# A change to a kernel

A Trainium2 kernel in Tile for eight cores. Each change is traced through the code before it is run; then its result is given, and at the end why.

## The inputs

From the reference program:

~~~python
D_MODEL = 1024
BATCH = 1
SEQ = 128
DEPTH = 2
DEC_BATCH = 1
DEC_SEQ = 1024
PAST_LEN = 128
GRID_W = 64
N_MIXERS = 2
EXPAND = 2
D_INNER = EXPAND * D_MODEL
N_HEADS = 8
HEAD_DIM = D_INNER // (2 * N_HEADS)
V_DIM = 2 * HEAD_DIM
AXIS_DIM = HEAD_DIM // 2
ROPE_BASE = 10000.0
N_FOURIER_GROUPS = 8
FOURIER_GROUP_DIM = D_INNER // N_FOURIER_GROUPS
N_FOURIER_LAYERS = (DEPTH + 1) // 2
N_ATTN_LAYERS = DEPTH // 2
Q_BLOCK = 128
EPS = 1e-6
LAMBDA_STD = 0.1
kernel_name = 'hybrid_fnet_diffattn_dit_step'
_drawn_inputs = setup_float32
def setup_float32(seed: int = 0) -> dict:
    key = jax.random.key(0)
    ks = jax.random.split(key, 19)
    nrm = jax.random.normal
    f32 = jnp.float32
    return {
        'x_prompt': nrm(ks[0], (BATCH, SEQ, D_MODEL), f32),
        'x_sample': nrm(ks[1], (DEC_BATCH, DEC_SEQ, D_MODEL), f32),
        'cache_k': nrm(ks[2], (DEC_BATCH, N_ATTN_LAYERS, PAST_LEN, N_HEADS, 2 * HEAD_DIM), f32),
        'cache_v': nrm(ks[3], (DEC_BATCH, N_ATTN_LAYERS, PAST_LEN, N_HEADS, V_DIM), f32),
        'c': nrm(ks[4], (DEC_BATCH, D_MODEL), f32),
        'c_ctx': nrm(ks[5], (D_MODEL,), f32),
        'norm_g': 1.0 + 0.01 * nrm(ks[6], (DEPTH, D_MODEL), f32),
        'w_ada': 0.5 * D_MODEL ** -0.5 * nrm(ks[7], (DEPTH, D_MODEL, 3 * D_MODEL), f32),
        'b_ada': 0.01 * nrm(ks[8], (DEPTH, 3 * D_MODEL), f32),
        'w_in_fourier': D_MODEL ** -0.5 * nrm(ks[9], (N_FOURIER_LAYERS, D_MODEL, 2 * D_INNER), f32),
        'w_out_fourier': D_INNER ** -0.5 * nrm(ks[10], (N_FOURIER_LAYERS, D_INNER, D_MODEL), f32),
        'w_in_attn': D_MODEL ** -0.5 * nrm(ks[11], (N_ATTN_LAYERS, D_MODEL, 4 * D_INNER), f32),
        'w_out_attn': D_INNER ** -0.5 * nrm(ks[12], (N_ATTN_LAYERS, D_INNER, D_MODEL), f32),
        'lam_q1': LAMBDA_STD * nrm(ks[13], (N_ATTN_LAYERS, HEAD_DIM), f32),
        'lam_k1': LAMBDA_STD * nrm(ks[14], (N_ATTN_LAYERS, HEAD_DIM), f32),
        'lam_q2': LAMBDA_STD * nrm(ks[15], (N_ATTN_LAYERS, HEAD_DIM), f32),
        'lam_k2': LAMBDA_STD * nrm(ks[16], (N_ATTN_LAYERS, HEAD_DIM), f32),
        'subln_g': 1.0 + 0.01 * nrm(ks[17], (N_ATTN_LAYERS, V_DIM), f32),
        'final_norm_g': 1.0 + 0.01 * nrm(ks[18], (D_MODEL,), f32),
    }
def setup_float32(seed=0):
    import zlib
    import numpy as np
    out = dict(_drawn_inputs(seed))
    spreads = {}
    factors = {'cache_k': 7.531,
     'cache_v': 6.55,
     'norm_g': 5.907,
     'b_ada': 4.032,
     'lam_q1': 64.0,
     'lam_k1': 64.0,
     'lam_q2': 7.231,
     'lam_k2': 7.907,
     'subln_g': 63.831,
     'final_norm_g': 32.638}
    for name, (base, spread) in spreads.items():
        noise = np.random.default_rng([zlib.crc32(name.encode()), seed]).standard_normal(out[name].shape)
        drawn = base * np.exp(spread * noise) if base else spread * noise
        out[name] = __import__('jax').numpy.asarray(drawn.astype(out[name].dtype))
    for name, factor in factors.items():
        out[name] = (out[name] * factor).astype(out[name].dtype)
    return out
def setup_inputs():
    return {k: jnp.asarray(v).astype(jnp.bfloat16) for k, v in setup_float32(0).items()}
~~~

## The kernel

This version passes the check below.

~~~python
import math
import numpy as np
import concourse.bass as bass
from concourse import mybir
from concourse.replica_groups import PhysicalAddress, get_dma_mask_from_physical, logical_to_physical_core_id
G = [list(range(8))]
BF = mybir.dt.bfloat16
F16 = mybir.dt.float16
F32 = mybir.dt.float32
AF = mybir.ActivationFunctionType
OP = mybir.AluOpType
AX = mybir.AxisListType
EPS = 1e-6
LAM_INIT = 0.8 - 0.6 * math.exp(-0.3)
def input_shard_spec():
    eight = ("core_a", "core_b", "hbm")
    return {
        "w_ada": (None, None, eight),
        "cache_k": (None, None, None, eight, None),
        "cache_v": (None, None, None, eight, None),
    }
def _tables():
    c = np.arange(256)
    def cs(f, a, b, n):
        return f(2 * np.pi * ((a[:, None] * b[None, :]) % n) / n)
    kc = np.arange(129)
    cc = cs(np.cos, c, kc, 256)
    ss = cs(np.sin, c, kc, 256)
    tp = np.concatenate([cc, ss], 1) / 1024.0
    tm = np.concatenate([cc, -ss], 1) / 1024.0
    t = np.stack([tp, tm], 0).reshape(2, 2, 128, 258).transpose(2, 0, 1, 3)
    m = np.arange(512)
    n = np.arange(512)
    cn = cs(np.cos, m, n, 1024).reshape(4, 128, 512).transpose(1, 0, 2)
    sn = cs(np.sin, m, n, 1024).reshape(4, 128, 512).transpose(1, 0, 2)
    seq = np.stack([cn, sn], 1)
    mp = np.arange(128)
    sc = math.sqrt(1024.0 / 128.0)
    seqp = np.stack([cs(np.cos, mp, mp, 128) * sc, cs(np.sin, mp, mp, 128) * sc], 1)
    alt = ((-1.0) ** np.arange(514))[None, :]
    rows = np.repeat(np.arange(16), 64)
    cols = np.tile(np.arange(64), 16)
    inv = 10000.0 ** (-np.arange(0, 64, 2) / 64.0)
    ar, ac = rows[:, None] * inv, cols[:, None] * inv
    ang = np.concatenate([ar, ar, ac, ac], -1).T
    rope = np.stack([np.cos(ang), np.sin(ang)], 1)
    rot = np.zeros((128, 128))
    for a in (0, 64):
        for j in range(32):
            rot[a + 32 + j, a + j] = -1.0
            rot[a + j, a + 32 + j] = 1.0
    eye = np.eye(128)
    f16 = lambda x: np.ascontiguousarray(x).astype(np.float16)
    return dict(
        t=f16(t.reshape(128, -1)),
        seq=f16(seq.reshape(128, -1)),
        seqp=f16(seqp.reshape(128, -1)),
        alt=f16(alt),
        altc=f16(np.repeat(((-1.0) ** np.arange(128))[:, None], 2, 1)),
        rope=f16(rope.reshape(128, -1)),
        re=f16(np.concatenate([rot, eye], 1)),
    )
def kernel(tc, ins, outs):
    nc = tc.nc
    V, S, PE, PL, SP = nc.vector, nc.scalar, nc.tensor, nc.gpsimd, nc.sync
    T = {k: nc.inline_tensor(v, name="tab_" + k) for k, v in _tables().items()}
    from contextlib import ExitStack
    with ExitStack() as es:
        pool = es.enter_context(tc.sbuf_pool(name="main", bufs=1))
        p0g = tc.sbuf_pool(name="p0", bufs=1)
        p0 = p0g.__enter__()
        cst = p0.tile([128, 2, 8], BF, name="cst")
        wada = [p0.tile([128, 8, 384], BF, name=f"wada{l}") for l in range(2)]
        xs_ = ins["x_sample"][0].rearrange("(n t) c -> t n c", t=128)
        xt = p0.tile([128, 9, 1024], BF, name="xt")
        re = pool.tile([128, 256], F16, name="re")
        rows = p0.tile([74, 128], BF, name="rows")
        SP.dma_start(out=cst[:, 0, :], in_=ins["c_ctx"].rearrange("(p k) -> p k", k=8))
        S.dma_start(out=wada[0][:], in_=ins["w_ada"][0].rearrange("(p k) c -> p k c", k=8))
        SP.dma_start(out=cst[:, 1, :], in_=ins["c"][0].rearrange("(p k) -> p k", k=8))
        SP.dma_start(out=xt[:, 0:2, :], in_=xs_[:, 0:2, :])
        S.dma_start(out=re[:], in_=T["re"][:, :])
        S.dma_start(out=xt[:, 2:4, :], in_=xs_[:, 2:4, :])
        SP.dma_start(out=rows[0:16, :], in_=ins["norm_g"].rearrange("l (k p) -> (l k) p", p=128))
        SP.dma_start(out=rows[16:64, :], in_=ins["b_ada"].rearrange("l (k p) -> (l k) p", p=128))
        SP.dma_start(out=rows[64:72, :], in_=ins["final_norm_g"].rearrange("(k p) -> k p", p=128))
        SP.dma_start(out=rows[72:74, :], in_=ins["subln_g"][0].rearrange("(k p) -> k p", p=128))
        pid = SP.partition_id()
        wf = p0.tile([128, 8, 512], BF, name="wf")
        wfi = ins["w_in_fourier"][0].rearrange("(k p) c -> p k c", p=128)
        SP.dma_start(out=wf[:, :, 0:256], in_=wfi[:, :, bass.ds(pid * 256, 256)])
        warm = pool.tile([128, 1], F32, name="warm")
        V.memset(warm[:], 0.0)
        S.activation(warm[:], warm[:], AF.Exp)
        rot, eye = re[:, 0:128], re[:, 128:256]
        eyeb = pool.tile([128, 128], BF, name="eyeb")
        PL.tensor_copy(eyeb[:], eye)
        ones = pool.tile([128, 128], BF, name="ones")
        V.memset(ones[:], 1.0)
        epsb = pool.tile([128, 1], F32, name="epsb")
        V.memset(epsb[:], EPS)
        mhalf = pool.tile([128, 80], F32, name="mhalf")
        V.memset(mhalf[:], -0.5)
        ps1 = tc.psum_pool(name="ps1", bufs=8)
        psp = ps1.__enter__()
        def bank(dt=F32, shape=(128, 512)):
            return psp.tile(list(shape), dt, name="acc", tag="acc")
        def allgather(dst, src, stream=None, pat="R p f -> S p R f"):
            with tc.collective(replica_groups=G, shared_outs=[dst], sems=1, stream=stream) as cc:
                (r,) = cc.sems
                inc = cc.remote_dma_broadcast_einops(dst, src, remote_sem=r, repeat=pat)
                cc.wait_inc(r, inc, acquire=[dst])
        def alltoall(dst, src, stream=None, pat="R p S f -> S p R f"):
            with tc.collective(replica_groups=G, shared_outs=[dst], sems=1, stream=stream) as cc:
                (r,) = cc.sems
                inc = cc.remote_dma_broadcast_einops(dst, src, remote_sem=r, rearrange=pat)
                cc.wait_inc(r, inc, acquire=[dst])
        def gather(cc, sem, dst, src, emit):
            for arm in tc.SwitchCoreId([mybir.EngineType.Pool, mybir.EngineType.SP], n=128):
                me = arm.logical % 8
                phys = [logical_to_physical_core_id(arm.logical - me + p) for p in range(8)]
                to = PhysicalAddress.from_phys(phys[0])
                masks = [get_dma_mask_from_physical(p, phys[0]) for p in phys[1:]]
                if me:
                    cc.remote_dma(
                        dst[:, me], src, remote_sem=sem, pid=to.pnc, routing_id=to.rid, dma_engine_mask=masks[me - 1]
                    )
                else:
                    cc.wait_entry_barrier(synchronizes=[dst[:, 1:8]])
                    cc.wait_inc(sem, sum(m.bit_count() for m in masks), acquire=[dst[:, 1:8]])
                    emit()
        cth = p0.tile([128, 2, 8], F32, name="cth")
        chi = p0.tile([128, 8, 2], F16, name="chi")
        def ada(l):
            a_ps = bank(F32, (128, 6))
            for j in range(3):
                for k in range(8):
                    PE.matmul(
                        a_ps[:, 2 * j : 2 * j + 2], wada[l][:, k, j * 128 : (j + 1) * 128], chi[:, k, :],
                        start=(k == 0), stop=(k == 7),
                    )
            am = pool.tile([128, 6], F32, name=f"am{l}")
            V.tensor_scalar(am[:], a_ps[:], 0.5, None, OP.mult)
            aa = pool.tile([128, 8, 6], F32, name=f"aa{l}")
            allgather(aa[:], am[:])
            return aa
        def params(l, aa):
            m = pool.tile([128, 24, 2], F32, name=f"m{l}")
            V.tensor_tensor(
                m[:], aa[:].rearrange("p r (j c) -> p (r j) c", c=2),
                gT[:, 16 + 24 * l : 40 + 24 * l].unsqueeze(2).to_broadcast([128, 24, 2]), op=OP.add,
            )
            gn = pool.tile([128, 8, 2], F32, name=f"gn{l}")
            V.scalar_tensor_tensor(
                gn[:], m[:, 8:16, :], 1.0, gT[:, 8 * l : 8 * l + 8].unsqueeze(2).to_broadcast([128, 8, 2]),
                op0=OP.add, op1=OP.mult,
            )
            return m[:, 0:8, :], gn, m[:, 16:24, :]
        ss = pool.tile([128, 9], F32, name="ss")
        ms = pool.tile([128, 9], F32, name="ms")
        rvx = pool.tile([128, 9], F32, name="rvx")
        xnA = pool.tile([128, 5, 1024], F16, name="xnA", tag="gA")
        xnB = pool.tile([128, 4, 1024], F16, name="xnB", tag="gB")
        xn = [xnA[:, 0:2], xnA[:, 2:4], xnB[:, 0:2], xnB[:, 2:4], xnA[:, 4:5]]
        def normalize(g):
            stats(g)
            scale(g)
        def stats(g):
            t0, t1 = 2 * g, min(2 * g + 2, 9)
            for t in range(t0, t1):
                if t % 2 == 0:
                    sq = p0.tile([128, 1024], BF, name="sqa", tag="sqa", bufs=1)
                    S.activation(sq[:], xt[:, t, :], AF.Square, accum_out=ss[:, t : t + 1])
                else:
                    sq = p0.tile([128, 1024], BF, name="sqv", tag="sqv", bufs=1)
                    V.scalar_tensor_tensor(
                        sq[:], xt[:, t, :], 1.0, xt[:, t, :], op0=OP.mult, op1=OP.mult, accum_out=ss[:, t : t + 1]
                    )
            V.tensor_scalar(ms[:, t0:t1], ss[:, t0:t1], 1.0 / 1024, EPS, OP.mult, OP.add)
            PL.tensor_tensor(rvx[:, t0:t1], ms[:, t0:t1], mhalf[:, 0 : t1 - t0], op=OP.pow)
        def scale(g):
            for t in range(2 * g, min(2 * g + 2, 9)):
                V.tensor_scalar(xn[g][:, t - 2 * g, :], xt[:, t, :], rvx[:, t : t + 1], None, OP.mult)
        hAB = pool.tile([128, 2, 8, 512], F16, name="hAB", tag="hAB")
        hA, hB = hAB[:, 0], hAB[:, 1]
        hP = pool.tile([128, 8, 128], F16, name="hP", tag="hP", bufs=1)
        E = mybir.EngineType
        with tc.manual_schedule(engines={E.Activation, E.DVE}):
            S.activation(cth[:], cst[:], AF.Tanh, scale=0.5)
            V.scalar_tensor_tensor(chi[:].rearrange("p k c -> p c k"), cth[:], 1.0, cst[:], op0=OP.add, op1=OP.mult)
            aa0 = ada(0)
            stats(0)
            stats(1)
            scale(0)
            r_ps = bank(BF, (128, 74))
            PE.transpose(r_ps[:], rows[:], eyeb[0:74, 0:74])
            gT = pool.tile([128, 74], F32, name="gT")
            V.tensor_copy(gT[:], r_ps[:])
            par = [params(0, aa0)]
            scale(1)
        def hold(dst, after):
            PL.tensor_copy(dst, after)
        late = aa0[:, 7, 0:2]
        for a in (4, 6):
            hold(xt[:, a, 0:2], late)
            SP.dma_start(out=xt[:, a : a + 2, :], in_=xs_[:, a : a + 2, :])
        hold(wf[:, 0, 256:258], late)
        SP.dma_start(out=wf[:, :, 256:512], in_=wfi[:, :, bass.ds(pid * 256 + 2048, 256)])
        hold(xt[:, 8, 0:2], late)
        SP.dma_start(out=xt[:, 8, :], in_=ins["x_prompt"][0])
        tt = p0.tile([128, 2, 2, 258], F16, name="tt")
        hold(tt[:, 0, 0, 0:2], late)
        SP.dma_start(out=tt[:].rearrange("p a b c -> p (a b c)"), in_=T["t"][:, :])
        seq = p0.tile([128, 2, 4, 512], F16, name="seq")
        hold(seq[:, 0, 0, 0:2], late)
        SP.dma_start(out=seq[:].rearrange("p a b c -> p (a b c)"), in_=T["seq"][:, :])
        seqp = p0.tile([128, 2, 128], F16, name="seqp")
        hold(seqp[:, 0, 0:2], late)
        SP.dma_start(out=seqp[:].rearrange("p a b -> p (a b)"), in_=T["seqp"][:, :])
        alt = p0.tile([1, 514], F16, name="alt")
        hold(alt[:, 0:2], late[0:1])
        SP.dma_start(out=alt[:], in_=T["alt"][:, :])
        altc = p0.tile([128, 2], F16, name="altc")
        hold(altc[:, 0:2], late)
        SP.dma_start(out=altc[:], in_=T["altc"][:, :])
        hold(wada[1][:, 0, 0:2], late)
        SP.dma_start(out=wada[1][:], in_=ins["w_ada"][1].rearrange("(p k) c -> p k c", k=8))
        xa = p0.tile([80, 1024], BF, name="xa")
        xb = p0.tile([64, 1024], BF, name="xb")
        hold(xa[:, 0:2], late[0:80])
        SP.dma_start(out=xa[0:64, :], in_=ins["x_sample"][0][bass.ds(pid * 64, 64), :])
        SP.dma_start(out=xa[64:80, :], in_=ins["x_prompt"][0][bass.ds(pid * 16, 16), :])
        hold(xb[:, 0:2], late[0:64])
        for q in range(4):
            SP.dma_start(out=xb[16 * q : 16 * q + 16, :], in_=ins["x_sample"][0][bass.ds(pid * 16 + 512 + 128 * q, 16), :])
        wof = pool.tile([128, 16, 1024], BF, name="wof", tag="W32")
        for q in range(4):
            hold(wof[:, 4 * q, 0:2], late)
            SP.dma_start(out=wof[:, 4 * q : 4 * q + 4, :], in_=ins["w_out_fourier"][0].rearrange("(k p) c -> p k c", p=128)[:, 4 * q : 4 * q + 4, :])
        wa = pool.tile([128, 8, 4, 256], BF, name="wa", tag="W16")
        wai = ins["w_in_attn"][0].rearrange("(k p) c -> p k c", p=128)
        def load_wa(j, after):
            hold(wa[:, 0, j, 0:2], after)
            SP.dma_start(out=wa[:, :, j], in_=wai[:, :, bass.ds(pid * 256 + 2048 * j, 256)])
        rope = pool.tile([128, 2, 1024], F16, name="rope")
        hold(rope[:, 0, 0:2], late)
        SP.dma_start(out=rope[:].rearrange("p a b -> p (a b)"), in_=T["rope"][:, :])
        ck = pool.tile([128, 256], BF, name="ck")
        hold(ck[:, 0:2], late)
        SP.dma_start(out=ck[:], in_=ins["cache_k"][0, 0, :, 0, :])
        lamv = pool.tile([128, 4, 128], BF, name="lamv")
        hold(lamv[:, 0, 0:2], late)
        for j, nm in enumerate(("lam_q1", "lam_k1", "lam_q2", "lam_k2")):
            SP.dma_start(out=lamv[:, j, :], in_=ins[nm][0].partition_broadcast(128))
        subr = pool.tile([128, 256], BF, name="subr")
        hold(subr[:, 0:2], late)
        SP.dma_start(out=subr[:], in_=ins["subln_g"][0].partition_broadcast(128))
        def mod0(dst, k, src, cond, n):
            sh, gn, _ = par[0]
            if n == 1 or k % 2:
                S.activation(
                    dst[:, k, :], src, AF.Identity, scale=gn[:, k, cond : cond + 1], bias=sh[:, k, cond : cond + 1]
                )
            else:
                V.tensor_scalar(
                    dst[:, k, :], src, gn[:, k, cond : cond + 1], sh[:, k, cond : cond + 1], OP.mult, OP.add
                )
        def modulate0(dst, gs, cond):
            n = sum(2 if g < 4 else 1 for g in gs)
            for k in range(8):
                ps = bank(F16, (128, n, 128))
                for j in range(n):
                    PE.transpose(ps[:, j, :], xn[gs[j // 2]][:, j % 2, k * 128 : (k + 1) * 128], eye)
                mod0(dst, k, ps[:].rearrange("p a b -> p (a b)"), cond, n)
        def warm_pe(n, lhs, rhs, getb):
            ps = getb(F32, (128, 512))
            for _ in range(n):
                PE.matmul(ps[:, 0 : rhs.shape[-1]], lhs, rhs, start=True, stop=True)
        warm_pe(5, eyeb[:], xt[:, 2, 0:512], bank)
        modulate0(hA, (0, 1), 1)
        uT = p0.tile([128, 2, 512], F16, name="uT")
        uR = p0.tile([128, 2, 514], F16, name="uR")
        uP = p0.tile([128, 2, 128], F16, name="uP")
        gS = p0.tile([128, 2, 1024], F16, name="gS")
        gP = p0.tile([128, 2, 128], F16, name="gP")
        V.memset(uR[:, :, 0:1], 0.0)
        def silu2(dst, src, n, p):
            th = p.tile([128, 512], F16, name="th", tag="th", bufs=2)
            S.activation(th[:, :n], src, AF.Tanh, scale=0.5)
            V.scalar_tensor_tensor(dst, th[:, :n], 1.0, src, op0=OP.add, op1=OP.mult)
        def project0(ci, h):
            ps = bank()
            hh = (hA, hB)[h]
            for k in range(8):
                PE.matmul(ps[:], wf[:, k, ci * 128 : (ci + 1) * 128], hh[:, k, :], start=(k == 0), stop=(k == 7))
            if ci >= 2:
                silu2(gS[:, ci - 2, h * 512 : (h + 1) * 512], ps[:], 512, p0)
            elif h == 0:
                S.copy(uT[:, ci, :], ps[:])
            else:
                V.tensor_copy(uR[:, ci, 1:513], ps[:, ::-1])
        def project0p():
            psP = bank(F32, (128, 4, 128))
            for ci in range(4):
                for k in range(8):
                    PE.matmul(psP[:, ci, :], wf[:, k, ci * 128 : (ci + 1) * 128], hP[:, k, :], start=(k == 0), stop=(k == 7))
            V.tensor_copy(uP[:], psP[:, 0:2, :])
            silu2(gP[:].rearrange("p a b -> p (a b)"), psP[:, 2:4, :].rearrange("p a b -> p (a b)"), 256, p0)
        for ci in range(4):
            project0(ci, 0)
        normalize(2)
        normalize(3)
        modulate0(hB, (2, 3), 1)
        project0(0, 1)
        project0(1, 1)
        normalize(4)
        modulate0(hP, (4,), 0)
        project0p()
        x0T = pool.tile([128, 8, 144], F32, name="x0T")
        NT = (80, 64)
        OFF = (0, 80)
        def transpose_x0(h, src):
            n = NT[h]
            p2 = bank(BF, (128, 8, n))
            for k in range(8):
                PE.transpose(p2[:, k, :], src[:, k * 128 : (k + 1) * 128], eyeb[:n, :n])
            S.copy(x0T[:, :, OFF[h] : OFF[h] + n], p2[:])
        A = p0.tile([128, 4, 512], F16, name="A")
        def spread(dst, src, parts):
            sv = src.rearrange("p (a b) -> p a b", a=2)
            dv = dst.rearrange("p (a b) -> p a b", a=4)
            V.tensor_copy(dv[:parts, 0:4:2, :], sv[:parts, :, 0:128])
            S.copy(dv[:parts, 1:4:2, :], sv[:parts, :, 128:0:-1])
        def channel_dft():
            for i in range(4):
                ps = bank(F32, (128, 258))
                for ct in range(2):
                    PE.matmul(ps[:], uT[:, ct, 128 * i : 128 * i + 128], tt[:, 0, ct, :], start=(ct == 0), stop=False)
                for ct in range(2):
                    PE.matmul(ps[:], uR[:, ct, 128 * i : 128 * i + 128], tt[:, 1, ct, :], start=False, stop=(ct == 1))
                spread(A[:, i, :], ps[:], 128)
            ps = bank(F32, (1, 258))
            for ct in range(2):
                PE.matmul(ps[:], uR[:, ct, 512:513], tt[:, 0, ct, :], start=(ct == 0), stop=(ct == 1))
            spread(Am[:], ps[:], 1)
            ps = bank(F32, (128, 258))
            for ct in range(2):
                PE.matmul(ps[:], uP[:, ct, :], tt[:, 0, ct, :], start=(ct == 0), stop=(ct == 1))
            spread(AP_[:], ps[:], 128)
        Am = p0.tile([1, 512], F16, name="Am")
        AP_ = p0.tile([128, 512], F16, name="AP_")
        channel_dft()
        P1, P2, Q1, Q2 = bank(), bank(), bank(), bank()
        for b_, (ps, c0, cs_) in enumerate(((Q1, 256, 1), (P1, 0, 0), (Q2, 384, 1), (P2, 128, 0))):
            for i in range(4):
                PE.matmul(ps[:], A[:, i, c0 : c0 + 128], seq[:, cs_, i, :], start=(i == 0), stop=(cs_ == 1 and i == 3))
            if cs_ == 0:
                PE.matmul(ps[:], Am[:, c0 : c0 + 128], alt[:, 0:512], start=False, stop=True)
        pm = bank(F32, (128, 2))
        for j in range(2):
            for i in range(4):
                PE.matmul(pm[:, j : j + 1], A[:, i, 128 * j : 128 * j + 128], altc[:, 0:1], start=(i == 0), stop=False)
            PE.matmul(pm[:, j : j + 1], Am[:, 128 * j : 128 * j + 128], alt[:, 0:1], start=False, stop=True)
        fP, fQ = bank(F32, (128, 2, 128)), bank(F32, (128, 2, 128))
        for j in range(2):
            PE.matmul(fP[:, j, :], AP_[:, 128 * j : 128 * j + 128], seqp[:, 0, :], start=True, stop=True)
            PE.matmul(fQ[:, j, :], AP_[:, 256 + 128 * j : 384 + 128 * j], seqp[:, 1, :], start=True, stop=True)
        par.append(params(1, ada(1)))
        project0(2, 1)
        project0(3, 1)
        transpose_x0(0, xa)
        transpose_x0(1, xb)
        oA = p0.tile([128, 8, 2, 80], F16, name="oA")
        oB = p0.tile([128, 8, 2, 64], F16, name="oB")
        qs = p0.tile([128, 2, 512], F16, name="qs")
        qP = p0.tile([128, 2, 128], F16, name="qP")
        S.copy(qP[:], fQ[:])
        dP = p0.tile([128, 2, 128], F16, name="dP")
        V.tensor_tensor(dP[:, 0], fP[:, 0], qP[:, 0], op=OP.subtract)
        V.tensor_tensor(dP[:, 1], fP[:, 1], qP[:, 1], op=OP.add)
        for j in range(2):
            V.tensor_tensor(
                oA[:, :, j, 64:80], dP[:, j].rearrange("p (r t) -> p r t", r=8),
                gP[:, j].rearrange("p (r t) -> p r t", r=8), op=OP.mult,
            )
        S.copy(qs[:, 0], Q1[:])
        S.copy(qs[:, 1], Q2[:])
        d = p0.tile([128, 2, 512], F16, name="d")
        e = p0.tile([128, 2, 512], F16, name="e")
        for j, ps in enumerate((P1, P2)):
            V.tensor_tensor(d[:, j], ps[:], qs[:, j], op=(OP.subtract, OP.add)[j])
            V.tensor_tensor(
                oA[:, :, j, 0:64], d[:, j].rearrange("p (r t) -> p r t", r=8),
                gS[:, j, 0:512].rearrange("p (r t) -> p r t", r=8), op=OP.mult,
            )
        rA = p0.tile([128, 8, 160], F16, name="rA")
        alltoall(rA[:], oA[:].rearrange("p s j t -> p s (j t)"), "x")
        for j in (1, 0, 2):
            load_wa(j, rA[:, 7, 0:2])
        for j, ps in enumerate((P1, P2)):
            V.tensor_copy(e[:, j, 0:1], pm[:, j : j + 1])
            V.tensor_tensor(e[:, j, 1:512], ps[:, 511:0:-1], qs[:, j, 511:0:-1], op=(OP.add, OP.subtract)[j])
            V.tensor_tensor(
                oB[:, :, j, :].rearrange("p r (q t) -> p q r t", q=4), e[:, j].rearrange("p (q r t) -> p q r t", q=4, r=8),
                gS[:, j, 512:1024].rearrange("p (q r t) -> p q r t", q=4, r=8), op=OP.mult,
            )
        rB = p0.tile([128, 8, 128], F16, name="rB")
        alltoall(rB[:], oB[:].rearrange("p s j t -> p s (j t)"), "y")
        load_wa(3, rB[:, 7, 0:2])
        x1T = pool.tile([128, 8, 144], F32, name="x1T")
        x1g = [pool.tile([128, 8, 80], F32, name="x1gA"), pool.tile([128, 8, 64], F32, name="x1gB")]
        h1m = [pool.tile([128, 8, 80], F16, name="h1A"), pool.tile([128, 8, 64], F16, name="h1B")]
        h1g = [pool.tile([128, 2, 8, 4, 80], F16, name="hgA", tag="gA"), pool.tile([128, 8, 8, 64], F16, name="hgB", tag="gB")]
        sh1, gn1, gt1 = par[1]
        shb = pool.tile([128, 8, 80], F16, name="shb")
        PL.tensor_copy(shb[:, :, 0:64], sh1[:, :, 1:2].to_broadcast([128, 8, 64]))
        PL.tensor_copy(shb[:, :, 64:80], sh1[:, :, 0:1].to_broadcast([128, 8, 16]))
        SEG = {0: (0, 80, ((0, 64, 1), (64, 80, 0))), 1: (80, 64, ((0, 64, 1),)), 2: (80, 48, ((0, 48, 1),)), 3: (128, 16, ((0, 16, 1),))}
        def outproj(ch, ct, w, src, gate, xin, xout, sq, getbank):
            off, n, parts = SEG[ch]
            r = src[:].rearrange("p r (j t) -> p (r j) t", j=2)
            ps = getbank(F32, (128, n))
            for k in range(16):
                PE.matmul(ps[:], w[:, k, ct * 128 : (ct + 1) * 128], r[:, k, :], start=(k == 0), stop=(k == 15))
            for a, b, cond in parts:
                V.scalar_tensor_tensor(
                    xout[:, ct, off + a : off + b], ps[:, a:b], gate[:, ct, cond : cond + 1],
                    xin[:, ct, off + a : off + b], op0=OP.mult, op1=OP.add,
                )
            if sq is not None:
                S.activation(sq[:, ct, 0:n], xout[:, ct, off : off + n], AF.Square)
        def rstd(ch, sq, getbank, p):
            n = SEG[ch][1]
            st = getbank(F32, (80, 1))
            for k in range(8):
                PE.matmul(st[:n], sq[:, k, 0:n], ones[:, 0:1], start=(k == 0), stop=(k == 7))
            ms = p.tile([80, 1], F32, name="oms1", tag="oms1", bufs=2)
            S.activation(ms[:n], st[:n], AF.Sqrt, bias=epsb[:n], scale=1.0 / 1024)
            rv = p.tile([80, 1], F32, name="orv1", tag="orv1", bufs=2)
            V.reciprocal(rv[:n], ms[:n])
            return rv
        wsq = pool.tile([128, 1], F32, name="wsq")
        V.tensor_scalar(wsq[:], gS[:, 1, 1023:1024], 0.0, 1.0, OP.mult, OP.add)
        S.activation(wsq[:], wsq[:], AF.Sqrt)
        sqx = [pool.tile([128, 8, 80], BF, name=f"sqx{h}") for h in range(2)]
        def out0(h, cts):
            for ct in cts:
                outproj(h, ct, wof, (rA, rB)[h], par[0][2], x0T, x1T, sqx[h], bank)
        def scale0(h, cts):
            for ct in cts:
                for a, b, cond in SEG[h][2]:
                    S.activation(
                        x1g[h][:, ct, a:b], x1T[:, ct, OFF[h] + a : OFF[h] + b], AF.Copy, scale=gn1[:, ct, cond : cond + 1]
                    )
        def stat0(h):
            n = NT[h]
            bc = bank(F32, (128, n))
            for k in range(8):
                PE.matmul(bc[:], ones[:], sqx[h][:, k, 0:n], start=(k == 0), stop=(k == 7))
            rs = pool.tile([128, 80], F32, name="rs", tag="rs", bufs=2)
            S.activation(rs[:, :n], bc[:], AF.Sqrt, bias=epsb[:], scale=1.0 / 1024)
            rb = pool.tile([128, 80], F32, name="rb", tag="rb", bufs=2)
            V.reciprocal(rb[:, :n], rs[:, :n])
            return rb
        def norm0(h, rb):
            n = NT[h]
            for q in range(2):
                sl = slice(4 * q, 4 * q + 4)
                V.tensor_tensor(
                    h1m[h][:, sl], x1g[h][:, sl], rb[:, :n].unsqueeze(1).to_broadcast([128, 4, n]), op=OP.mult
                )
                V.tensor_tensor(h1m[h][:, sl], h1m[h][:, sl], shb[:, sl, 0:n], op=OP.add)
                if h == 0:
                    allgather(
                        h1g[0][:, q].rearrange("p r k t -> p r (k t)"), h1m[0][:, sl].rearrange("p k t -> p (k t)"),
                        ("x", None)[q],
                    )
            if h == 1:
                allgather(h1g[1][:].rearrange("p r k t -> p r (k t)"), h1m[1][:].rearrange("p k t -> p (k t)"), "y")
        E = mybir.EngineType
        with tc.manual_schedule(engines={E.PE, E.Activation, E.DVE}):
            for ct in range(8):
                out0(0, range(ct, ct + 1))
                if ct >= 1:
                    scale0(0, range(ct - 1, ct))
            out0(1, range(0, 1))
            rb = stat0(0)
            scale0(0, range(7, 8))
            norm0(0, rb)
            for ct in range(1, 8):
                out0(1, range(ct, ct + 1))
                scale0(1, range(ct - 1, ct))
            scale0(1, range(7, 8))
            rb = stat0(1)
            S.activation(wsq[:], rb[:, 0:1], AF.Exp, scale=0.0)
            norm0(1, rb)
        p0g.__exit__(None, None, None)
        p1 = es.enter_context(tc.sbuf_pool(name="p1", bufs=1, reuse_waits="tile"))
        getbank = [bank]
        def bank2(dt=F32, shape=(128, 512)):
            return getbank[0](dt, shape)
        vt = p1.tile([128, 9, 256], BF, name="vt")
        SP.dma_start(out=vt[:, 8, :], in_=ins["cache_v"][0, 0, :, 0, :])
        woa = pool.tile([128, 16, 1024], BF, name="woa", tag="W32")
        hAB = pool.tile([128, 2, 8, 512], F16, name="hAB1", tag="hAB")
        hA, hB = hAB[:, 0], hAB[:, 1]
        hP = pool.tile([128, 8, 128], F16, name="hP", tag="hP", bufs=1)
        def copyA(q, eng):
            for k in range(4 * q, 4 * q + 4):
                (S.copy if eng is S else eng.tensor_copy)(hA[:, k, :].rearrange("p (r t) -> p r t", r=8), tokA(k))
                (S.copy if eng is S else eng.tensor_copy)(hP[:, k, :].rearrange("p (r t) -> p r t", r=8), tokP(k))
        def copyB(k, eng):
            (S.copy if eng is S else eng.tensor_copy)(hB[:, k, :].rearrange("p (q r t) -> p q r t", q=4, r=8), tokB(k))
        def tokA(k):
            return h1g[0][:, k // 4, :, k % 4, 0:64]
        def tokP(k):
            return h1g[0][:, k // 4, :, k % 4, 64:80]
        def tokB(k):
            return h1g[1][:, :, k, :].rearrange("p r (q t) -> p q r t", t=16)
        kT = p1.tile([128, 2, 1152], F16, name="kT")
        qT = p1.tile([128, 2, 1024], F16, name="qT")
        kP = p1.tile([128, 2, 128], F16, name="kP")
        qPr = p1.tile([128, 2, 128], F16, name="qPr")
        vP = p1.tile([128, 256], BF, name="vP")
        sg = p1.tile([128, 9, 256], BF, name="sg")
        kvo = p1.tile([128, 512], BF, name="kvo")
        SC = 128.0 ** -0.5
        subs = p1.tile([128, 256], F32, name="subs")
        PL.tensor_scalar(subs[:], subr[:], 0.5 * (1.0 - LAM_INIT), None, OP.mult)
        ckh = p1.tile([128, 256], F16, name="ckh")
        V.tensor_copy(ckh[:], ck[:])
        ckp = bank2(F16, (128, 2, 128))
        for c in range(2):
            PE.transpose(ckp[:, c, :], ckh[:, c * 128 : (c + 1) * 128], eye)
        V.tensor_copy(kT[:, :, 1024:1152], ckp[:])
        pending = []
        def flush():
            while pending:
                pending.pop(0)()
        def project_qk(h, which, c, ps=None, ks=range(8)):
            src = (tokA, tokB)[h]
            dst = (qT, kT)[which]
            if ps is None:
                ps = bank2()
            for k in ks:
                PE.matmul(ps[:], wa[:, k, which, c * 128 : (c + 1) * 128], src(k), start=(k == 0), stop=(k == 7))
            if 7 not in ks:
                return ps
            raw = p1.tile([128, 512], F16, name="raw", tag="raw", bufs=3)
            S.activation(raw[:], ps[:], AF.Copy, scale=(SC if which == 0 else 1.0))
            sl = slice(h * 512, h * 512 + 512)
            xc = p1.tile([128, 512], F16, name="xc", tag="xc", bufs=3)
            xs = p1.tile([128, 512], F16, name="xs", tag="xs", bufs=3)
            V.tensor_tensor(xs[:], raw[:], rope[:, 1, sl], op=OP.mult)
            V.tensor_tensor(xc[:], raw[:], rope[:, 0, sl], op=OP.mult)
            flush()
            def finish():
                p2 = bank2()
                PE.matmul(p2[:], rot, xs[:], start=True, stop=True)
                V.tensor_tensor(dst[:, c, sl], p2[:], xc[:], op=OP.add)
            pending.append(finish)
        def project_vg(i, lhs):
            ps = bank2()
            for k in range(8):
                if k == 6:
                    flush()
                PE.matmul(ps[:], lhs(k), wa[:, k, 2:4, :].rearrange("p a b -> p (a b)"), start=(k == 0), stop=(k == 7))
            th = p1.tile([128, 256], F16, name="tg", tag="tg", bufs=2)
            S.activation(th[:], ps[:, 256:512], AF.Tanh, scale=0.5)
            if i == 8:
                V.tensor_copy(vP[:], ps[:, 0:256])
                V.tensor_copy(kvo[:, 256:512], ps[:, 0:256])
            else:
                V.tensor_copy(vt[:, i, :], ps[:, 0:256])
            s2 = p1.tile([128, 256], F16, name="s2", tag="s2", bufs=2)
            V.scalar_tensor_tensor(s2[:], th[:], 1.0, ps[:, 256:512], op0=OP.add, op1=OP.mult)
            PL.tensor_tensor(sg[:, i, :], s2[:], subs[:], op=OP.mult)
        lp = p1.tile([128, 2, 128], F32, name="lp")
        V.tensor_tensor(lp[:, 0], lamv[:, 0], lamv[:, 1], op=OP.mult)
        V.tensor_tensor(lp[:, 1], lamv[:, 2], lamv[:, 3], op=OP.mult)
        ls = pool.tile([128, 2], F32, name="ls")
        V.tensor_reduce(ls[:], lp[:], AX.X, OP.add)
        le = pool.tile([128, 2], F32, name="le")
        zb = p1.tile([128, 1], F32, name="zb")
        V.tensor_scalar(zb[:], wsq[:], 0.0, None, OP.mult)
        S.activation(le[:], ls[:], AF.Exp, bias=zb[:])
        nlam = pool.tile([128, 1], F32, name="nlam")
        V.tensor_tensor(nlam[:], le[:, 1:2], le[:, 0:1], op=OP.subtract)
        V.tensor_scalar(nlam[:], nlam[:], -LAM_INIT, None, OP.add)
        aoA = p1.tile([128, 8, 2, 80], BF, name="aoA")
        aoB = p1.tile([128, 8, 2, 48], BF, name="aoB")
        ao7 = p1.tile([128, 2, 128], BF, name="ao7")
        st_ = {}
        def region(i, c):
            if i == 8:
                return st_["ps8"][:, c, :]
            return sbig[c][:, 0:1152]
        def scores(i, c):
            if not 0 <= i <= 8:
                return
            if i == 8:
                if c == 0:
                    st_["ps8"] = bank2(F32, (128, 2, 128))
                PE.matmul(region(i, c), qPr[:, c, :], kP[:, c, :], start=True, stop=True)
            else:
                jobs = ((0, 512, 0), (512, 512, 512), (1024, 128, 1024))
                for a, n, ka in jobs:
                    PE.matmul(
                        region(i, c)[:, a : a + n], qT[:, c, i * 128 : (i + 1) * 128], kT[:, c, ka : ka + n],
                        start=True, stop=True,
                    )
            nm = p1.tile([128, 1], F32, name="nm", tag="nm", bufs=4)
            V.tensor_reduce(nm[:], region(i, c), AX.X, OP.max, negate=True)
            st_[("nm", i, c)] = nm
        def expo(i, c):
            if not 0 <= i <= 8:
                return
            w = 128 if i == 8 else 1152
            p = p1.tile([128, 1152], BF, name="p", tag="p", bufs=4)
            z = p1.tile([128, 1], F32, name="z", tag="z", bufs=6)
            S.activation(p[:, 0:w], region(i, c), AF.Exp, bias=st_.pop(("nm", i, c))[:], accum_out=z[:])
            st_[("p", i, c)] = (p, z)
        def diag(i, c):
            if not 0 <= i <= 8:
                return
            p, z = st_[("p", i, c)]
            r = p1.tile([128, 1], F32, name="r", tag="r", bufs=6)
            V.reciprocal(r[:], z[:])
            dg = p1.tile([128, 128], BF, name="dg", tag="dg", bufs=5)
            PL.tensor_scalar(dg[:], eyeb[:], r[:], 1.0 if c == 0 else nlam[:], OP.mult, OP.mult)
            st_[("d", i, c)] = (p, dg)
        def combine(i, part):
            if not 0 <= i <= 8:
                return
            nt = 1 if i == 8 else 9
            (p0_, d0), (p1_, d1) = st_[("d", i, 0)], st_[("d", i, 1)]
            if part == 0:
                st_[("a", i)] = p1.tile([128, 9, 128], BF, name="aT", tag="aT", bufs=2)
            aT = st_[("a", i)]
            a, b = 4 * part, min(4 * part + 4, nt)
            ps = bank2(F32, (128, 4, 128))
            for t in range(a, b):
                PE.matmul(ps[:, t - a, :], p0_[:, t * 128 : (t + 1) * 128], d0[:], start=True, stop=False)
                PE.matmul(ps[:, t - a, :], p1_[:, t * 128 : (t + 1) * 128], d1[:], start=False, stop=True)
            S.copy(aT[:, a:b, :], ps[:, 0 : b - a, :])
        def value(i, a=0, b=9):
            if not 0 <= i <= 8:
                return
            nt = 1 if i == 8 else 9
            aT = st_[("a", i)]
            if a == 0:
                st_[("o", i)] = bank2(F32, (128, 256))[:]
            o = st_[("o", i)]
            for t in range(a, min(b, nt)):
                PE.matmul(o, aT[:, t, :], vP[:] if i == 8 else vt[:, t, :], start=(t == 0), stop=(t == nt - 1))
        def head_out(i):
            if not 0 <= i <= 8:
                return
            o = st_.pop(("o", i))
            sq = p1.tile([128, 256], BF, name="osq", tag="osq", bufs=2)
            ss = p1.tile([128, 1], F32, name="oss", tag="oss", bufs=4)
            S.activation(sq[:], o, AF.Square, accum_out=ss[:])
            og = p1.tile([128, 256], BF, name="og", tag="og", bufs=3)
            V.tensor_tensor(og[:], o, sg[:, i, :], op=OP.mult)
            ms = p1.tile([128, 1], F32, name="oms", tag="oms", bufs=4)
            rv = p1.tile([128, 1], F32, name="orv", tag="orv", bufs=4)
            dr = p1.tile([128, 128], BF, name="dr", tag="dr", bufs=3)
            if i >= 6 and i != 8:
                S.activation(ms[:], ss[:], AF.Sqrt, bias=epsb[:], scale=1.0 / 256)
                V.reciprocal(rv[:], ms[:])
                V.tensor_scalar(dr[:], eyeb[:], rv[:], None, OP.mult)
            else:
                V.tensor_scalar(ms[:], ss[:], 1.0 / 256, EPS, OP.mult, OP.add)
                PL.tensor_tensor(rv[:], ms[:], mhalf[:, 0:1], op=OP.pow)
                PL.tensor_scalar(dr[:], eyeb[:], rv[:], None, OP.mult)
            st_[("g", i)] = og, dr
        def store(i):
            if not 0 <= i <= 8:
                return
            og, dr = st_.pop(("g", i))
            tp = bank2(F32, (128, 2, 128))
            for j in range(2):
                PE.matmul(tp[:, j, :], og[:, j * 128 : (j + 1) * 128], dr[:], start=True, stop=True)
            if i == 8:
                V.tensor_copy(aoA[:, :, :, 64:80], tp[:].rearrange("p j (r t) -> p r j t", r=8))
            elif i < 4:
                V.tensor_copy(aoA[:, 2 * i : 2 * i + 2, :, 0:64], tp[:].rearrange("p j (r t) -> p r j t", r=2))
            elif i == 7:
                V.tensor_copy(ao7[:], tp[:])
            else:
                q = i - 4
                V.tensor_copy(aoB[:, :, :, 16 * q : 16 * q + 16], tp[:].rearrange("p j (r t) -> p r j t", r=8))
        copyA(0, PL)
        early = [project_qk(0, w, c, None, range(4)) for w in (1, 0) for c in range(2)]
        for which in (1, 0):
            for c in range(2):
                project_qk(0, which, c, early.pop(0), range(4, 8))
        copyA(1, V)
        psP = bank2(F32, (128, 4, 128))
        for which in range(2):
            for c in range(2):
                for k in range(8):
                    PE.matmul(
                        psP[:, 2 * which + c, :], wa[:, k, which, c * 128 : (c + 1) * 128], tokP(k), start=(k == 0), stop=(k == 7),
                    )
        flush()
        S.activation(qPr[:], psP[:, 0:2, :], AF.Copy, scale=SC)
        V.tensor_copy(kP[:], psP[:, 2:4, :])
        for k in range(8):
            copyB(k, PL)
        project_vg(8, lambda k: hP[:, k, :])
        kpn = bank2(F16, (128, 256))
        for c in range(2):
            PE.transpose(kpn[:, c * 128 : (c + 1) * 128], kP[:, c, :], eye)
        V.tensor_copy(kvo[:, 0:256], kpn[:])
        for i in range(2):
            project_vg(i, lambda k, i=i: hA[:, k, i * 128 : (i + 1) * 128])
        for c in range(2):
            scores(8, c)
            expo(8, c)
            diag(8, c)
        for i in range(2, 4):
            project_vg(i, lambda k, i=i: hA[:, k, i * 128 : (i + 1) * 128])
        combine(8, 0)
        value(8)
        head_out(8)
        for c in range(2):
            project_qk(1, 1, c)
        project_vg(4, lambda k: hB[:, k, 0:128])
        store(8)
        flush()
        kvg = pool.tile([128, 8, 512], BF, name="kvg", tag="gA")
        allgather(kvg[:], kvo[:])
        SP.dma_start(out=outs[2][0, 0], in_=kvg[:, :, 0:256])
        SP.dma_start(out=outs[3][0, 0], in_=kvg[:, :, 256:512])
        for q in range(4):
            hold(woa[:, 4 * q, 0:2], kvg[:, 7, 510:512])
            SP.dma_start(out=woa[:, 4 * q : 4 * q + 4, :], in_=ins["w_out_attn"][0].rearrange("(k p) c -> p k c", p=128)[:, 4 * q : 4 * q + 4, :])
        woh = p1.tile([128, 2, 1024], BF, name="woh")
        hold(woh[:, 0, 0:2], kvg[:, 7, 510:512])
        SP.dma_start(
            out=woh[:], in_=ins["w_out_attn"][0].rearrange("(k p) c -> p k c", p=128)[:, bass.ds(pid * 2, 2), :]
        )
        ps1.__exit__(None, None, None)
        ps2g = tc.psum_pool(name="ps2", bufs=1, reuse_waits="tile")
        ps2 = ps2g.__enter__()
        getbank[0] = lambda dt, shape: ps2.tile(list(shape), dt, name="b2", tag="b2", bufs=2)
        sbig = [ps2.tile([128, 1536], F32, name=f"s{c}") for c in range(2)]
        scores(0, 0)
        scores(0, 1)
        expo(0, 0)
        diag(0, 0)
        expo(0, 1)
        scores(1, 0)
        for i in range(1, 3):
            project_vg(4 + i, lambda k, i=i: hB[:, k, i * 128 : (i + 1) * 128])
        for c in range(2):
            project_qk(1, 0, c)
        project_vg(7, lambda k: hB[:, k, 384:512])
        ar = [p1.tile([128, 8, 2 * SEG[c][1]], BF, name=f"ar{c}") for c in (0, 2)]
        ao = [aoA, aoB]
        pout = p1.tile([128, 8, 8, 16], F16, name="pout")
        rec = p1.tile([128, 8, 128], F16, name="rec")
        x2T = p1.tile([128, 8, 144], F32, name="x2T")
        sq2 = [p1.tile([128, 8, NT[h]], BF, name=f"sq2{h}") for h in range(2)]
        xf = [p1.tile([128, 8, NT[h]], BF, name=f"xf{h}") for h in range(2)]
        yg = [pool.tile([NT[h], 8, 1024], BF, name=f"yg{h}", tag=("W16", "hAB")[h]) for h in range(2)]
        def exchange(z):
            alltoall(ar[z][:], ao[z][:].rearrange("p s j t -> p s (j t)"), "xy"[z])
        def project_out(cts, gb=None):
            for ct in cts:
                outproj(0, ct, woa, ar[0], gt1, x1T, x2T, None, gb or bank2)
        def square_out(cts):
            for ct in cts:
                S.activation(sq2[0][:, ct, :], x2T[:, ct, 0:80], AF.Square)
                S.activation(xf[0][:, ct, :], x2T[:, ct, 0:80], AF.Copy, scale=gT[:, 64 + ct : 65 + ct])
        def project_partial():
            for q in range(2):
                ps = bank2(F32, (128, 4, 128))
                for c in range(4):
                    ct = 4 * q + c
                    for j in range(2):
                        PE.matmul(
                            ps[:, c, :], woh[:, j, ct * 128 : (ct + 1) * 128], ao7[:, j, :], start=(j == 0), stop=(j == 1)
                        )
                o, i = pout[:, :, 4 * q : 4 * q + 4, :], ps[:].rearrange("p c (s t) -> p s c t", s=8)
                if q == 0:
                    V.tensor_copy(o, i)
                else:
                    S.copy(o, i)
            alltoall(rec[:], pout[:].rearrange("p s c t -> p s (c t)"), "x")
        def sum_partial():
            ps = bank2(F32, (128, 8, 16))
            for r in range(8):
                PE.matmul(ps[:].rearrange("p c t -> p (c t)"), eye, rec[:, r, :], start=(r == 0), stop=(r == 7))
            evict(ps, slice(0, 8), 48, 16)
        def evict(ps, cs_, t0, n):
            nc_ = cs_.stop - cs_.start
            tm = p1.tile([128, nc_, n], F32, name="tm", tag=f"tm{n}", bufs=2)
            V.tensor_tensor(tm[:], ps[:], gt1[:, cs_, 1:2].to_broadcast([128, nc_, n]), op=OP.mult)
            sl = slice(80 + t0, 80 + t0 + n)
            V.tensor_tensor(x2T[:, cs_, sl], tm[:], x1T[:, cs_, sl], op=OP.add)
            S.activation(sq2[1][:, cs_, t0 : t0 + n], x2T[:, cs_, sl], AF.Square)
            V.tensor_tensor(
                xf[1][:, cs_, t0 : t0 + n], x2T[:, cs_, sl],
                gT[:, 64 + cs_.start : 64 + cs_.stop].unsqueeze(2).to_broadcast([128, nc_, n]), op=OP.mult,
            )
        def project_out_small(q):
            r = ar[1][:].rearrange("p r (j t) -> p (r j) t", j=2)
            ps = bank2(F32, (128, 2, 48))
            for c in range(2):
                ct = 2 * q + c
                for k in range(16):
                    PE.matmul(ps[:, c, :], woa[:, k, ct * 128 : (ct + 1) * 128], r[:, k, :], start=(k == 0), stop=(k == 15))
            return ps
        def evict_small(q, ps):
            sl = slice(80, 128)
            for c in range(2):
                ct = 2 * q + c
                V.scalar_tensor_tensor(
                    x2T[:, ct, sl], ps[:, c, :], gt1[:, ct, 1:2], x1T[:, ct, sl], op0=OP.mult, op1=OP.add
                )
            S.activation(sq2[1][:, 2 * q : 2 * q + 2, 0:48], x2T[:, 2 * q : 2 * q + 2, sl], AF.Square)
            for ct in (2 * q, 2 * q + 1):
                S.activation(xf[1][:, ct, 0:48], x2T[:, ct, sl], AF.Copy, scale=gT[:, 64 + ct : 65 + ct])
        def final_transpose(h, ks):
            n = NT[h]
            if ks[0] == 0:
                st_[("tp", h)] = [bank2(BF, (80, n, 128)) for n in (5, 3)]
            for k in ks:
                PE.transpose(st_[("tp", h)][k // 5][:n, k % 5, :], xf[h][:, k, :], eyeb[:])
        def final(h, cc, rv):
            n = NT[h]
            tp = st_.pop(("tp", h))
            y = p1.tile([n, 1024], BF, name=f"y{h}")
            V.tensor_scalar(y[:, 0:640], tp[0][:n].rearrange("p a b -> p (a b)"), rv[:n], None, OP.mult)
            S.activation(y[:, 640:1024], tp[1][:n].rearrange("p a b -> p (a b)"), AF.Copy, scale=rv[:n])
            def emit():
                for src, rs in ((y[:].unsqueeze(1), slice(0, 1)), (yg[h][:, 1:8], slice(1, 8))):
                    if h == 0:
                        SP.dma_start(
                            out=outs[1][0][0:512].rearrange("(r t) c -> t r c", t=64)[:, rs], in_=src[0:64]
                        )
                        SP.dma_start(out=outs[0][0].rearrange("(r t) c -> t r c", t=16)[:, rs], in_=src[64:80])
                    else:
                        for q in range(4):
                            SP.dma_start(
                                out=outs[1][0][512 + 128 * q : 640 + 128 * q].rearrange("(r t) c -> t r c", t=16)[:, rs],
                                in_=src[16 * q : 16 * q + 16],
                            )
            gather(cc, cc.sems[h], yg[h][:], y[:], emit)
        def warm_sqrt():
            w = p1.tile([128, 1], F32, name="wsq2")
            V.tensor_scalar(w[:], st_[("p", 7, 1)][1][:], 0.0, 1.0, OP.mult, OP.add)
            S.activation(w[:], w[:], AF.Sqrt)
        E = mybir.EngineType
        with tc.manual_schedule(engines={E.PE, E.Activation, E.DVE, E.Pool}):
            for i in range(7):
                diag(i, 1)
                store(i - 2)
                head_out(i - 1)
                scores(i + 1, 1)
                expo(i + 1, 0)
                diag(i + 1, 0)
                if i == 5:
                    exchange(0)
                combine(i, 0)
                combine(i, 1)
                if i < 6:
                    scores(i + 2, 0)
                    combine(i, 2)
                    expo(i + 1, 1)
                else:
                    expo(7, 1)
                    project_out((0,), lambda dt, shape: sbig[0][:, 0:80])
                    combine(i, 2)
                    diag(7, 1)
                    warm_sqrt()
                    project_out((1,), lambda dt, shape: sbig[0][:, 512:592])
                value(i)
            store(5)
            head_out(6)
            ps2g.__exit__(None, None, None)
            ps3 = es.enter_context(tc.psum_pool(name="ps3", bufs=1, reuse_waits="tile"))
            for q in range(8):
                ps3.tile([128, 512], F32, name=f"c{q}", tag=f"c{q}")
            ring = [0, 2, 3, 4, 5, 6, 7, 1]
            def bank3(dt, shape):
                ring.append(ring.pop(0))
                return ps3.tile(list(shape), dt, name=f"c{ring[-1]}", tag=f"c{ring[-1]}")
            getbank[0] = bank3
            for part in range(3):
                combine(7, part)
            project_out((2,))
            store(6)
            exchange(1)
            project_out((3,))
            square_out(range(0, 2))
            value(7)
            head_out(7)
            square_out(range(2, 4))
            project_out((4, 5))
            store(7)
            square_out((4, 5))
            project_out((6, 7))
            square_out((6, 7))
            final_transpose(0, range(0, 6))
            project_partial()
            with tc.collective(replica_groups=G, shared_outs=[yg[0][:], yg[1][:]], sems=2) as cc:
                final_transpose(0, range(6, 8))
                final(0, cc, rstd(0, sq2[0], bank2, p1))
                evict_small(0, project_out_small(0))
                evict_small(1, project_out_small(1))
                sum_partial()
                evict_small(2, project_out_small(2))
                evict_small(3, project_out_small(3))
                final_transpose(1, range(0, 6))
                rv = rstd(1, sq2[1], bank2, p1)
                final_transpose(1, range(6, 8))
                final(1, cc, rv)
~~~

## The check

Each version is built for the chip and then run in the instruction-level simulator with its race detector on. The run must end, and the outputs must be finite and agree with the reference within bounds. A version can fail by a data race, a semaphore race, a deadlock, NaN or inf, wrong values, a read of memory that it has not written, or a refusal by the build. The simulator fills memory that was never written with NaN and refuses most reads of bytes that still belong to an earlier tile. Tile gives a tile its slot at its first write; tiles of one tag take their slots in the order in which the code first writes them, while other ready work may be reordered; a deadlock over slots is found when the kernel is built.

## Change 1, to the kernel above

~~~diff
--- before.py
+++ after.py
@@ -832,23 +832,23 @@
         def final(h, cc, rv):
             n = NT[h]
             tp = st_.pop(("tp", h))
-            y = p1.tile([n, 1024], BF, name=f"y{h}")
+            y = p1.tile([n, 1024], BF, name="y0")[:] if h == 0 else yg[1][:, 0]
             V.tensor_scalar(y[:, 0:640], tp[0][:n].rearrange("p a b -> p (a b)"), rv[:n], None, OP.mult)
             S.activation(y[:, 640:1024], tp[1][:n].rearrange("p a b -> p (a b)"), AF.Copy, scale=rv[:n])
             def emit():
-                for src, rs in ((y[:].unsqueeze(1), slice(0, 1)), (yg[h][:, 1:8], slice(1, 8))):
-                    if h == 0:
+                if h == 0:
+                    for src, rs in ((y.unsqueeze(1), slice(0, 1)), (yg[0][:, 1:8], slice(1, 8))):
                         SP.dma_start(
                             out=outs[1][0][0:512].rearrange("(r t) c -> t r c", t=64)[:, rs], in_=src[0:64]
                         )
                         SP.dma_start(out=outs[0][0].rearrange("(r t) c -> t r c", t=16)[:, rs], in_=src[64:80])
-                    else:
-                        for q in range(4):
-                            SP.dma_start(
-                                out=outs[1][0][512 + 128 * q : 640 + 128 * q].rearrange("(r t) c -> t r c", t=16)[:, rs],
-                                in_=src[16 * q : 16 * q + 16],
-                            )
-            gather(cc, cc.sems[h], yg[h][:], y[:], emit)
+                else:
+                    for q in range(4):
+                        SP.dma_start(
+                            out=outs[1][0][512 + 128 * q : 640 + 128 * q].rearrange("(r t) c -> t r c", t=16),
+                            in_=yg[1][16 * q : 16 * q + 16],
+                        )
+            gather(cc, cc.sems[h], yg[h][:], y, emit)
         def warm_sqrt():
             w = p1.tile([128, 1], F32, name="wsq2")
             V.tensor_scalar(w[:], st_[("p", 7, 1)][1][:], 0.0, 1.0, OP.mult, OP.add)
~~~

### Trace

1. The diff, in order.
 - `y = ... if h == 0 else yg[1][:, 0]`: for h=1 the private tile `y1` in `p1` (64 partitions, 2048 bytes each) goes. The result is built in slot 0 of `yg[1]`, shape [64, 8, 1024] BF, pool tag `hAB`. For h=0, `y` becomes an AP of tile `y0`.
 - `emit`, h=0: same two sources and the same four DMAs, with `y.unsqueeze(1)`.
 - `emit`, h=1: eight DMAs (two sources by four q) become four, each reading `yg[1][16 * q : 16 * q + 16]`, all eight slots.
 - `gather(cc, cc.sems[h], yg[h][:], y, emit)`: the source on h=1 now lies in the same tile as the destination.
 - No PSUM bank and no semaphore changes.

2. Shapes and indexing. `yg[1][:, 0]` drops one dimension: [64, 1024]. `y[:, 0:640]` is [64, 640]. The source `tp[0][:n]` is [64, 5, 128], flattened to 640, so the sizes agree. `y[:, 640:1024]` is 384 columns against 3 x 128 = 384. For h=0, `y` is [80, 1024] and `y.unsqueeze(1)` is [80, 1, 1024]. `src[0:64]` goes to the 64-row sample output and `src[64:80]` to the 16-row prompt output, both with `rs` = 0:1. These match.

3. Output rows for h=1. At q=0 the destination is rows 512..639, viewed as t=16, r=8, c=1024, and the source is partitions 0..15 with 8 x 1024 elements. At q=1 it is rows 640..767 from partitions 16..31; at q=3, rows 896..1023 from partitions 48..63. Row 512 + 128q + 16r + t comes from partition 16q + t, slot r. Before, r=0 came from `y` and r=1..7 from slots 1..7. Slot 0 now holds what `y` held on core 0, so the row map is unchanged. Four DMAs write disjoint row blocks. No output element is named twice.

4. Who fills each slot on core 0? Slot 0 occupies bytes 0..2047 of each partition of `yg[1]`, and is written by `V.tensor_scalar` (bytes 0..1279) and `S.activation` (bytes 1280..2047). Slots 1..7, bytes 2048..16383, come from the peers: core me writes `dst[:, me]`. At me=1 that is bytes 2048..4095, at me=4 bytes 8192..10239, at me=7 bytes 14336..16383. No peer writes slot 0, because `if me:` excludes me=0. All bytes read by the new DMA have a writer, and no remote write overlaps a local one.

5. Is the local half waited for? The merged DMA reads a region with three sources of order: the Vector write, the Activation write, and `cc.wait_inc(sem, ..., acquire=[dst[:, 1:8]])`. The first two are ordinary writes of a tile, traced under `yg[1]` before `emit` reads the same tile, so they give ordinary read-after-write dependencies. The third stands before `emit()` in the me=0 arm and covers exactly slots 1..7. Slot 0 is outside the acquire and needs none, since its writers are local. The wait count, the sum of the masks' bits, is unchanged: the same seven peers send one DMA each.

6. What of cores 1..7? There the source is local `yg[1]` slot 0 and the destination is slot me of core 0. At me=1 the source is bytes 0..2047 and the destination starts at byte 2048; even if the destination were treated as local it would not touch the source. Slot 0 is written by Vector and Activation and then read by the remote DMA, the same chain that `y1` had. Core 0 writes nothing to its peers, so nothing can overwrite a source in flight, and no later line writes `yg[1]`.

7. Can the write to slot 0 hit bytes still in use? `yg[1]` takes tag `hAB` in `pool` with one slot, previously `hAB1`. Readers of `hAB1` are the projections: `project_vg(7, ...)` on columns 384..511 of `hB` is the last. `project_qk` takes `tokA` and `tokB`, which read `h1g`, not `hAB`. All these matmuls stand before the `manual_schedule` block with `final`. The tile must wait for their release whether the collective or Vector claims it. The collective already names `yg[1][:]` in `shared_outs` and thus needed that release in the passing version.

8. Does that add a cycle? The Vector write to slot 0 waits for the matmuls that read `hAB1`, long finished, plus `rstd(1, ...)` and the transposes. Nothing among those waits on `sems[1]`. The entry barrier for core 0 is `wait_entry_barrier(synchronizes=[dst[:, 1:8]])`, which again leaves slot 0 out. Peers write slots 1..7 only once core 0 has made the buffer ready, and that readiness depends on the release of `hAB1`, not on slot 0's content. No new edge from a peer's send back to core 0's write of slot 0 is visible.

9. One question stays: `shared_outs=[yg[0][:], yg[1][:]]` covers slot 0 as well, and a local engine now writes inside that range within the `with` block. If the collective treats the whole range as foreign until acquired, the write could be refused or ordered wrongly. The printed lines show ranges handled per slice: barrier and acquire both name `1:8`, never the whole tile. The code of the collective itself is not printed, so its treatment of slot 0 cannot be settled further, and the Trainium skill does not say. At byte level slot 0 has one local writer pair and later readers.

10. Engine legality. Vector and Activation write SBUF BF from PSUM BF sources, as before; the start is partition 0, element aligned. The output DMA is plain BF to BF from SP, with dim 0 stepping partitions and later dims inside the row, which the Trainium skill's DMA page requires. Its slowest dimension is 16 on both sides. Descriptors number at most 16 x 8 rows of 2048 bytes, far below the limit of 65,535 per engine on the skill's DMA page. Space in `p1` shrinks by 2048 bytes per partition.

11. Weighing. Values, rows, semaphore counts and slot release all hold. The riskiest new access is the local write to `yg[1][:, 0]` inside the collective that shares the whole tile; it is closed by `dst[:, me]` with me from 1 to 7 and by barrier and acquire being limited to `dst[:, 1:8]`. The leftover risk is a rule of the collective on unacquired parts of `shared_outs`. The forecast is that the version passes.

Verdict before the run: it passes the check (chance of passing: 76 in 100).

### Result

The version passed the check.

## Why change 1 passed

A near version read memory that it had not written, or went out of bounds:

~~~text
concourse.bass_interp.WorkerFailure: Worker process crashed during simulation: 1 (exit code 1)
Worker 1 raised ValueError: y1_2818: access pattern [[16384, 4], [1, 16384]] at element offset 0, with 2-byte elements, spans bytes [0, 32768) of each partition, counted from the tensor's first byte there, but the tensor's bytes there are [0, 2048). On trn2 a run past the end does not wrap into the next partition: it lands on whatever is allocated after the tensor in the same one. Keep the access inside the tensor, or allocate one tensor that covers the whole range
~~~

From that version to this one:

~~~diff
--- before.py
+++ after.py
@@ -833,22 +833,21 @@
             n = NT[h]
             tp = st_.pop(("tp", h))
-            y = p1.tile([n, 1024], BF, name=f"y{h}")
+            y = p1.tile([n, 1024], BF, name="y0")[:] if h == 0 else yg[1][:, 0]
             V.tensor_scalar(y[:, 0:640], tp[0][:n].rearrange("p a b -> p (a b)"), rv[:n], None, OP.mult)
             S.activation(y[:, 640:1024], tp[1][:n].rearrange("p a b -> p (a b)"), AF.Copy, scale=rv[:n])
             def emit():
-                for src, rs in ((y[:].unsqueeze(1), slice(0, 1)), (yg[h][:, 1:8], slice(1, 8))):
-                    if h == 0:
+                if h == 0:
+                    for src, rs in ((y.unsqueeze(1), slice(0, 1)), (yg[0][:, 1:8], slice(1, 8))):
                         SP.dma_start(
                             out=outs[1][0][0:512].rearrange("(r t) c -> t r c", t=64)[:, rs], in_=src[0:64]
                         )
                         SP.dma_start(out=outs[0][0].rearrange("(r t) c -> t r c", t=16)[:, rs], in_=src[64:80])
-                    else:
-                        o = outs[1][0][512:1024].rearrange("(q r t) c -> q t r c", q=4, t=16)[:, :, rs]
-                        if rs.start == 0:
-                            SP.dma_start(out=o, in_=src.rearrange("(q t) r c -> q t r c", q=4))
-                        else:
-                            for q in range(4):
-                                SP.dma_start(out=o[q], in_=src[16 * q : 16 * q + 16])
-            gather(cc, cc.sems[h], yg[h][:], y[:], emit)
+                else:
+                    for q in range(4):
+                        SP.dma_start(
+                            out=outs[1][0][512 + 128 * q : 640 + 128 * q].rearrange("(r t) c -> t r c", t=16),
+                            in_=yg[1][16 * q : 16 * q + 16],
+                        )
+            gather(cc, cc.sems[h], yg[h][:], y, emit)
         def warm_sqrt():
             w = p1.tile([128, 1], F32, name="wsq2")
~~~

The easiest place to break is the 1024-column result for h=1, now moved into `yg[1][:, 0]`, and the DMAs that carry it out. `emit` reads `yg[1][16 * q : 16 * q + 16]`: dim 0 steps partitions, 16 of them, and the later dims cover 8 x 1024 elements, the tile's own 16384-byte row.

The near version built one DMA from `src.rearrange("(q t) r c -> q t r c", q=4)` on `y1`. That puts partitions in two dims. With r=1 and 1024 elements per row, q steps 16 x 1024 = 16384 elements and t, r, c merge, giving the message's `[[16384, 4], [1, 16384]]`. It spans 32768 bytes where the tensor has 2048. The deciding rule, in the message and on the Trainium skill's SBUF and DMA pages, is that only dim 0 reaches other partitions. The Python loop over `q` keeps to it; the kernel before the change had the same loop.

Sharing the tile is also sound by the code. Peers write `dst[:, me]` with me 1 to 7, and `acquire=[dst[:, 1:8]]` makes core 0's later read of those slots wait for the count; `wait_inc` itself stops no engine. Slot 0 has only local writers, Vector and Activation, ordered by tile tracking before the read.

On a chip. No chip run of this version is shown, and a pass in the simulator leaves that open.

The trace in hindsight. The forecast was right. Steps 4 and 5 decided it: slots 1 to 7 come from peers under the acquire, slot 0 from two local engines. Step 10 named the rule that the near version broke, dim 0 alone stepping partitions, though only in passing.

The recount agrees: bytes 0..1279 and 1280..2047 in slot 0, 8192..10239 for me=4, rows 896..1023 for q=3.

Step 9 left open how the collective treats a local write to an unacquired part of `shared_outs`; its code is not printed. The result settles that for build and simulator: the write is accepted and no race is reported.

To carry over. When output DMAs from an SBUF tile are merged or their source is moved, check that partitions stay in dim 0 of each access pattern, and that the remote slots lie under the acquire while the local slot has only local writers.
